# Expert stage: right half of the down projection computed from float32r high and low parts, with new split buffers, semaphores and steps on the tensor, scalar and vector engines

A Trainium2 kernel in raw Bass, reviewed for correctness before it was run.

## The reference

~~~python
import jax, jax.numpy as jnp
from jax import lax
import numpy as np
D_MODEL = 1024
BATCH = 1
SEQ = 2048
DEPTH = 1
N_META = 16
CONV_WIDTH = 512
CONV_K = 31
N_HEADS = 8
HEAD_DIM = 64
ATTN_WIDTH = N_HEADS * HEAD_DIM
Q_BLOCK = 128
N_GROUPS = 8
EXPERTS_PER_GROUP = 8
N_EXPERTS = N_GROUPS * EXPERTS_PER_GROUP
TOP_K = 2
D_EXPERT = 256
ROW_BLOCK = 256
RMS_EPS = 1e-6
LN_EPS = 1e-5
IN_SPLITS = (2 * CONV_WIDTH, ATTN_WIDTH, ATTN_WIDTH, ATTN_WIDTH, N_HEADS, D_MODEL, D_MODEL)
IN_COLS = sum(IN_SPLITS)
kernel_name = "hybrid_conformer_fox_hmoe_block"
def rmsnorm(x, g):
    xf = x.astype(jnp.float32)
    y = xf * lax.rsqrt(jnp.mean(xf * xf, axis=-1, keepdims=True) + RMS_EPS)
    return (y * g.astype(jnp.float32)).astype(x.dtype)
def layernorm(x, g, b):
    xf = x.astype(jnp.float32)
    mu = jnp.mean(xf, axis=-1, keepdims=True)
    var = jnp.mean(jnp.square(xf - mu), axis=-1, keepdims=True)
    y = (xf - mu) * lax.rsqrt(var + LN_EPS)
    return (y * g.astype(jnp.float32) + b.astype(jnp.float32)).astype(x.dtype)
def conformer_conv(u, dw_w, dw_b, ln_g, ln_b, w_pw, b_pw):
    a = u[..., :CONV_WIDTH] * jax.nn.sigmoid(u[..., CONV_WIDTH:])
    a = lax.conv_general_dilated(a, dw_w[:, None, :], window_strides=(1,),
                                 padding=[(CONV_K - 1, 0)],
                                 dimension_numbers=('NWC', 'WIO', 'NWC'),
                                 feature_group_count=CONV_WIDTH) + dw_b
    a = jax.nn.silu(layernorm(a, ln_g, ln_b))
    return a @ w_pw + b_pw
def forgetting_attention(q, k, v, logf):
    L = q.shape[1]
    c = jnp.cumsum(logf, axis=1).transpose(0, 2, 1)
    scale = HEAD_DIM ** -0.5
    def block(q0, q1):
        t = jnp.arange(q0, q1)
        s = jnp.arange(q1)
        logits = jnp.einsum('bqhd,bkhd->bhqk', q[:, q0:q1], k[:, :q1]).astype(jnp.float32) * scale
        logits = logits + c[:, :, q0:q1, None] - c[:, :, None, :q1]
        logits = jnp.where(s[None, :] <= t[:, None], logits, -jnp.inf)
        p = jax.nn.softmax(logits, axis=-1)
        return jnp.einsum('bhqk,bkhd->bqhd', p.astype(v.dtype), v[:, :q1])
    n_blocks = (L - N_META) // Q_BLOCK
    bounds = [(0, N_META)] + [(N_META + i * Q_BLOCK, N_META + (i + 1) * Q_BLOCK) for i in range(n_blocks)]
    return jnp.concatenate([block(q0, q1) for (q0, q1) in bounds], axis=1)
def hierarchical_moe(xt, w_group, b_group, w_router, b_router, w_gate, w_up, w_down):
    N = xt.shape[0]
    g_logits = (xt @ w_group).astype(jnp.float32) + b_group.astype(jnp.float32)
    g_prob = jax.nn.softmax(g_logits, axis=-1)
    g_idx = jnp.argmax(g_logits, axis=-1).astype(jnp.int32)
    g_w = jnp.take_along_axis(g_prob, g_idx[:, None], axis=1)
    e_logits = ((xt @ w_router).astype(jnp.float32) + b_router.astype(jnp.float32)).reshape(N, N_GROUPS, EXPERTS_PER_GROUP)
    e_logits = jnp.take_along_axis(e_logits, g_idx[:, None, None], axis=1)[:, 0]
    top_l, top_i = lax.top_k(e_logits, TOP_K)
    w = jax.nn.softmax(top_l, axis=-1) * g_w
    A = N * TOP_K
    e_id = (g_idx[:, None] * EXPERTS_PER_GROUP + top_i.astype(jnp.int32)).reshape(A)
    tok = jnp.repeat(jnp.arange(N, dtype=jnp.int32), TOP_K)
    wa = w.reshape(A)
    order = jnp.argsort(e_id)
    se, stok, sw = e_id[order], tok[order], wa[order]
    counts = jnp.zeros((N_EXPERTS,), jnp.int32).at[e_id].add(1)
    start = jnp.cumsum(counts) - counts
    padded = (counts + ROW_BLOCK - 1) // ROW_BLOCK * ROW_BLOCK
    pend = jnp.cumsum(padded)
    pstart = pend - padded
    dest = pstart[se] + jnp.arange(A, dtype=jnp.int32) - start[se]
    n_blocks = -(-A // ROW_BLOCK) + N_EXPERTS
    P = n_blocks * ROW_BLOCK
    buf_tok = jnp.full((P,), N, jnp.int32).at[dest].set(stok)
    buf_w = jnp.zeros((P,), jnp.float32).at[dest].set(sw)
    blk_e = jnp.minimum(jnp.searchsorted(pend, jnp.arange(n_blocks, dtype=jnp.int32) * ROW_BLOCK, side='right'),
                        N_EXPERTS - 1).astype(jnp.int32)
    x_pad = jnp.concatenate([xt, jnp.zeros((1, xt.shape[1]), xt.dtype)], axis=0)
    xin = x_pad[buf_tok].reshape(n_blocks, ROW_BLOCK, xt.shape[1])
    def expert_block(args):
        xb, e = args
        hb = jax.nn.silu(xb @ w_gate[e]) * (xb @ w_up[e])
        return hb @ w_down[e]
    yb = lax.map(expert_block, (xin, blk_e)).reshape(P, xt.shape[1])
    y = yb.astype(jnp.float32) * buf_w[:, None]
    out = jax.ops.segment_sum(y, buf_tok, num_segments=N + 1)[:N]
    return out.astype(xt.dtype)
def setup_inputs(seed: int = 0) -> dict:
    key = jax.random.key(seed)
    ks = jax.random.split(key, 24)
    f32 = jnp.float32
    nrm = lambda k, shape, scale: jax.random.normal(k, shape, f32) * scale
    return {
        "x": nrm(ks[0], (BATCH, SEQ, D_MODEL), 1.0),
        "meta": nrm(ks[1], (N_META, D_MODEL), 1.0),
        "norm1_g": 1.0 + nrm(ks[2], (DEPTH, D_MODEL), 0.02),
        "w_in": nrm(ks[3], (DEPTH, D_MODEL, IN_COLS), D_MODEL ** -0.5),
        "b_in": nrm(ks[4], (DEPTH, IN_COLS), 0.02),
        "dw_w": nrm(ks[5], (DEPTH, CONV_K, CONV_WIDTH), CONV_K ** -0.5),
        "dw_b": nrm(ks[6], (DEPTH, CONV_WIDTH), 0.02),
        "conv_ln_g": 1.0 + nrm(ks[7], (DEPTH, CONV_WIDTH), 0.02),
        "conv_ln_b": nrm(ks[8], (DEPTH, CONV_WIDTH), 0.02),
        "w_conv_out": nrm(ks[9], (DEPTH, CONV_WIDTH, D_MODEL), CONV_WIDTH ** -0.5),
        "b_conv_out": nrm(ks[10], (DEPTH, D_MODEL), 0.02),
        "q_norm_g": 1.0 + nrm(ks[11], (DEPTH, HEAD_DIM), 0.02),
        "k_norm_g": 1.0 + nrm(ks[12], (DEPTH, HEAD_DIM), 0.02),
        "b_forget": jax.random.uniform(ks[13], (DEPTH, N_HEADS), f32, 1.0, 3.0),
        "w_attn_out": nrm(ks[14], (DEPTH, ATTN_WIDTH, D_MODEL), ATTN_WIDTH ** -0.5),
        "w_out": nrm(ks[15], (DEPTH, D_MODEL, D_MODEL), D_MODEL ** -0.5),
        "norm2_g": 1.0 + nrm(ks[16], (DEPTH, D_MODEL), 0.02),
        "w_group": nrm(ks[17], (DEPTH, D_MODEL, N_GROUPS), D_MODEL ** -0.5),
        "b_group": nrm(ks[18], (DEPTH, N_GROUPS), 0.01),
        "w_router": nrm(ks[19], (DEPTH, D_MODEL, N_EXPERTS), D_MODEL ** -0.5),
        "b_router": nrm(ks[20], (DEPTH, N_EXPERTS), 0.01),
        "w_gate": nrm(ks[21], (DEPTH, N_EXPERTS, D_MODEL, D_EXPERT), D_MODEL ** -0.5),
        "w_up": nrm(ks[22], (DEPTH, N_EXPERTS, D_MODEL, D_EXPERT), D_MODEL ** -0.5),
        "w_down": nrm(ks[23], (DEPTH, N_EXPERTS, D_EXPERT, D_MODEL), D_EXPERT ** -0.5),
    }
def reference(x, meta, norm1_g, w_in, b_in, dw_w, dw_b, conv_ln_g, conv_ln_b, w_conv_out, b_conv_out,
              q_norm_g, k_norm_g, b_forget, w_attn_out, w_out, norm2_g, w_group, b_group, w_router,
              b_router, w_gate, w_up, w_down):
    B = x.shape[0]
    h = jnp.concatenate([jnp.broadcast_to(meta[None].astype(x.dtype), (B, N_META, D_MODEL)), x], axis=1)
    L = h.shape[1]
    split_pts = list(np.cumsum(IN_SPLITS)[:-1])
    for l in range(DEPTH):
        xn = rmsnorm(h, norm1_g[l])
        proj = xn @ w_in[l] + b_in[l]
        u_conv, q, k, v, f_logit, gate_c, gate_a = jnp.split(proj, split_pts, axis=-1)
        y_conv = conformer_conv(u_conv, dw_w[l], dw_b[l], conv_ln_g[l], conv_ln_b[l],
                                w_conv_out[l], b_conv_out[l])
        q = rmsnorm(q.reshape(B, L, N_HEADS, HEAD_DIM), q_norm_g[l])
        k = rmsnorm(k.reshape(B, L, N_HEADS, HEAD_DIM), k_norm_g[l])
        v = v.reshape(B, L, N_HEADS, HEAD_DIM)
        logf = jax.nn.log_sigmoid(f_logit.astype(jnp.float32) + b_forget[l].astype(jnp.float32))
        o = forgetting_attention(q, k, v, logf).reshape(B, L, ATTN_WIDTH)
        y_attn = o @ w_attn_out[l]
        merged = jax.nn.sigmoid(gate_c) * y_conv + jax.nn.sigmoid(gate_a) * y_attn
        h = h + merged @ w_out[l]
        hn = rmsnorm(h, norm2_g[l]).reshape(B * L, D_MODEL)
        y_moe = hierarchical_moe(hn, w_group[l], b_group[l], w_router[l], b_router[l],
                                 w_gate[l], w_up[l], w_down[l])
        h = h + y_moe.reshape(B, L, D_MODEL)
    return h[:, N_META:]
_drawn_inputs = setup_inputs
def setup_inputs(seed=0):
    import zlib
    import numpy as np
    out = dict(_drawn_inputs(seed))
    spreads = {}
    factors = {'norm1_g': 3.673,
     'b_in': 2.807,
     'conv_ln_g': 3.786,
     'conv_ln_b': 4.315,
     'b_conv_out': 3.013,
     'q_norm_g': 6.257,
     'k_norm_g': 5.761,
     'norm2_g': 2.751,
     'b_group': 4.077,
     'b_router': 6.298}
    for name, (base, spread) in spreads.items():
        noise = np.random.default_rng([zlib.crc32(name.encode()), seed]).standard_normal(out[name].shape)
        drawn = base * np.exp(spread * noise) if base else spread * noise
        out[name] = __import__('jax').numpy.asarray(drawn.astype(out[name].dtype))
    for name, factor in factors.items():
        out[name] = (out[name] * factor).astype(out[name].dtype)
    return out
~~~

## The kernel before

This version passed the check below.

Parts that the change does not touch are left out, as marked.

~~~python
from contextlib import ExitStack
import concourse.bass as bass
import concourse.mybir as mybir
from concourse.alu_op_type import AluOpType as ALU
F32 = mybir.dt.float32
F32R = mybir.dt.float32r
BF16 = mybir.dt.bfloat16
I32 = mybir.dt.int32
U32 = mybir.dt.uint32
ACT = mybir.ActivationFunctionType
AX = mybir.AxisListType
P = 128
D = 1024
DC = D // P
SEQ = 2048
META = 16
L = META + SEQ
NT = SEQ // P
CW = 512
CT = CW // P
TAPS = 31
HEADS = 8
HD = 64
PAIRS = HEADS // 2
GROUPS = 8
PER_GROUP = 8
EXPERTS = GROUPS * PER_GROUP
DE = 256
RMS_EPS = 1e-6
LN_EPS = 1e-5
PAD = P - META
KT = NT + 1
KCOLS = KT * P
COL_Q = 2 * CW
COL_K = COL_Q + HEADS * HD
COL_V = COL_K + HEADS * HD
COL_F = COL_V + HEADS * HD
COL_G = COL_F + HEADS
CHUNKS = [(0, 412), (412, 412), (824, 412), (1236, 414), (1650, 414)]
XCHUNKS = [(META + 512 * i, 512) for i in range(SEQ // 512)]
TAP_SLOTS = 32
def register_waits(sem):
# ... lines 43 to 50 left out
    return wait
def raw(ap):
    return ap.bitcast(F32)
def pair_matmuls(pe, out, lhs, rhs, first, last):
    pe.matmul(out, lhs[0], rhs[0], start=first, stop=False)
    pe.matmul(out, lhs[0], rhs[1], start=False, stop=False)
    return pe.matmul(out, lhs[1], rhs[0], start=False, stop=last)
def stage_project(nc, x, meta, norm1_g, w_in, b_in, dw_w, dw_b, q_norm_g, k_norm_g, b_forget,
                  conv_d, gate_d, qk_d, v_d, decay_d):
    with ExitStack() as ctx:
        def sb(name, shape, dt=F32):
            return ctx.enter_context(nc.sbuf_tensor("project_" + name, shape, dt))
        def sem(name):
            return nc.alloc_semaphore("project_" + name)
# ... lines 65 to 85 left out
        bank = ctx.enter_context(nc.psum_tensor("project_bank", [P, 8, 512], F32))
# ... lines 87 to 128 left out
        LATER_FIRST = [CHUNKS[i] for i in (1, 2, 3, 0, 4)]
        FRONT_CHUNKS = [LATER_FIRST, LATER_FIRST, XCHUNKS, XCHUNKS, XCHUNKS, XCHUNKS]
        N_FRONT, N_QK, N_V = 6 * CT, 2 * PAIRS, PAIRS
        FRONT_COUNT = [sum(len(c) - 1 for c in FRONT_CHUNKS[:j]) for j in range(7)]
        QK_COUNT = CT * FRONT_COUNT[6]
        V_COUNT = QK_COUNT + 4 * N_QK
        F_COUNT = V_COUNT + 4 * N_V
        XN = [0, 1]
        XIN = [3, 4]
# ... lines 138 to 205 left out
        def _(pool):
# ... lines 207 to 238 left out
            def split_w(n, b, loads, width=P):
# ... lines 240 to 243 left out
                nc.gpsimd.tensor_tensor(w_lo[:, b, :, 0:width], w_raw[:, b, :, 0:width],
                                        raw(w_hi[:, b, :, 0:width]), ALU.subtract).then_inc(w_split, 1)
            with pool.Fori(0, CT) as ct:
                for j in range(6):
# ... lines 248 to 256 left out
        def _(pe):
# ... lines 258 to 287 left out
            BESIDE = {8: (0, range(0, 3)), 9: (0, range(3, 6)), 10: (0, range(6, 8)),
# ... lines 289 to 340 left out
        def _(act):
# ... lines 342 to 350 left out
            def tokens_hi(t, b, rows):
                wait(act, xn_turned, t + 1)
                col = t * P + META if rows == P else 0
                nc.scalar.activation(xnT_hi[:, :, bass.ds(col, rows)],
                                     bank[:, 4 + 2 * b:6 + 2 * b, :].rearrange("p b (c t) -> p (b c) t", t=P)[:, :, 0:rows],
                                     ACT.Copy).then_inc(xn_hi_ready, 1)
            square_tokens(0, 0, 1, P)
            with act.Fori(0, NT // 2 - 1) as it:
# ... lines 359 to 388 left out
            def pair_tile(it, b):
# ... lines 390 to 395 left out
                def high_of(g):
                    at, size = CHUNKS[g % 5]
                    wait(act, qn_ready, it * 10 + (g + 1))
                    nc.scalar.activation(work[:, 1 + 2 * (g // 5 % 2), at:at + size].bitcast(F32R),
                                         work[:, 0, at:at + size], ACT.Copy).then_inc(q_hi_ready, 1)
                first = isinstance(it, int) and it * 2 + b == 0
                last = isinstance(it, int) and it * 2 + b == N_QK - 1
# ... lines 403 to 424 left out
            with act.Fori(0, N_V // 2) as it:
                for b in range(2):
# ... lines 427 to 433 left out
                    for g in range(5):
# ... lines 435 to 437 left out
                        nc.scalar.activation(
                            value_half(b, 4 * g, tiles, 0).bitcast(F32R),
                            bank[:, 5 + r, 0:tiles * P].rearrange("p (t h e) -> p t h e", h=2, e=HD),
                            ACT.Copy).then_inc(v_hi_ready, 1)
                    wait(act, v_lo_ready, it * 10 + (5 * b + 5 + 2))
                    act.dma_start(v_d[it * 2 + b], work[:, 1 + 2 * b:3 + 2 * b, :].rearrange("p s n -> p (s n)"))\
# ... lines 444 to 457 left out
        def _(dve):
# ... lines 459 to 480 left out
            def tokens_lo(t, b, rows):
                dve.wait_ge(xn_hi_ready, t + 1)
                dst = bass.ds(t * P + META if rows == P else 0, rows)
                nc.vector.tensor_tensor(xnT_lo[:, :, dst],
                                        bank[:, 4 + 2 * b:6 + 2 * b, :].rearrange("p b (c t) -> p (b c) t", t=P)[:, :, 0:rows],
                                        raw(xnT_hi[:, :, dst]), ALU.subtract).then_inc(xn_lo_ready, 1)
            scale_tokens(0, 0, P)
            with dve.Fori(0, NT // 2 - 1) as it:
# ... lines 489 to 538 left out
            def pair_tile(it, b):
                def low_of(g):
# ... lines 541 to 543 left out
                    nc.vector.tensor_tensor(work[:, slot + 1, at:at + size].bitcast(F32R),
                                            work[:, 0, at:at + size], work[:, slot, at:at + size],
                                            ALU.subtract).then_inc(q_lo_ready, 1)
                dve.wait_ge(qk_stored[b], it * 32 + 16)
                for i, (at, size) in enumerate(CHUNKS):
# ... lines 549 to 567 left out
            with dve.Fori(0, N_V // 2) as it:
                for b in range(2):
                    for g in range(5):
# ... lines 571 to 573 left out
                        nc.vector.tensor_tensor(
                            value_half(b, 4 * g, tiles, 1).bitcast(F32R),
                            bank[:, 5 + r, 0:tiles * P].rearrange("p (t h e) -> p t h e", h=2, e=HD),
                            value_half(b, 4 * g, tiles, 0), ALU.subtract).then_inc(v_lo_ready, 1)
            for s in v_stored:
                dve.wait_ge(s, 16 + 16 * (N_V // 2))
# ... lines 580 to 594 left out
            nc.vector.tensor_tensor_scan(work[0:HEADS, 4, 0:L], work[0:HEADS, 2, 0:L], work[0:HEADS, 3, 0:L],
                                         0.0, ALU.mult, ALU.subtract).then_inc(f_vec, 1)
def stage_attend(nc, qk_d, v_d, decay_d, o_d, inv_d):
    with ExitStack() as ctx:
        def sb(name, shape, dt=F32):
            return ctx.enter_context(nc.sbuf_tensor("attend_" + name, shape, dt))
        def sem(name):
            return ctx.enter_context(nc.semaphore("attend_" + name))
        wait = register_waits(sem)
        ORDER = [i for j in range(NT // 2) for i in (NT - 1 - j, j)]
        UNITS = 2 * NT
        TILE = [ORDER[u % NT] for u in range(UNITS)]
        N_GROUP = [-(-(i + 2) // 4) for i in TILE]
        FIRST = [sum(N_GROUP[:u]) for u in range(UNITS + 1)]
        PAIR_GROUPS = FIRST[-1]
        AHEAD = 3
        LAG = 2
        BUF = 4
        GROUP = [(u, g) for u in range(UNITS) for g in range(N_GROUP[u])]
# ... lines 614 to 630 left out
        s_bank = ctx.enter_context(nc.psum_tensor("attend_s_bank", [P, 3, 512], F32))
        t_bank = ctx.enter_context(nc.psum_tensor("attend_t_bank", [P, 3, 512], F32))
        o_bank = ctx.enter_context(nc.psum_tensor("attend_o_bank", [P, 2, 512], F32))
# ... lines 634 to 648 left out
        block = ctx.enter_context(nc.Block())
        def before(it, j):
            return it * PAIR_GROUPS + (max(0, j - 2) + 1)
        def over_pairs(eng, start, pair):
# ... lines 653 to 719 left out
        def _(pe):
# ... lines 721 to 723 left out
            def score(it, u, g):
                h, j = u // NT, FIRST[u] + g
                if u % NT == 0 and g == 0:
                    pe.wait_ge(head_loaded[h], it * 112 + 112)
                pe.wait_ge(s_read, before(it, j))
                a, e, ba, be = columns(u, g)
                out = s_bank[:, j % 3, ba:be]
# ... lines 731 to 737 left out
            def turn(it, u, g):
                j = FIRST[u] + g
                if g == 0:
                    pe.wait_ge(exp_done, it * UNITS + (u + 3))
                pe.wait_ge(lo_done, before(it, j))
                for t in range(4 * g, min(4 * g + 4, TILE[u] + 2)):
                    m = nc.tensor.transpose(t_bank[:, j % 3, (t % 4) * P:(t % 4 + 1) * P],
# ... lines 745 to 779 left out
            pe.wait_ge(lo_done, PAIRS * PAIR_GROUPS + 1)
            nc.tensor.transpose(t_bank[:, 0, 0:P], inv_sum[:, :], ident[:, :]).then_inc(inv_done, 1)
        @block.scalar
        def _(act):
# ... lines 784 to 799 left out
            def high(it, u, g):
                j = FIRST[u] + g
                n = min(4, TILE[u] + 2 - 4 * g)
                act.wait_ge(pv_done, before(it, j))
                wait(act, turned, it * PAIR_GROUPS + (j + 2))
                nc.scalar.activation(pT[:, j % 3, 0:n, 0, :],
                                     t_bank[:, j % 3, 0:n * P].rearrange("p (t q) -> p t q", q=P), ACT.Copy)\
                  .then_inc(hi_done, 1)
            def take_output(it, m):
                act.wait_ge(o_added, it * UNITS + (2 * m + 2))
                wait(act, pv_done, it * PAIR_GROUPS + (FIRST[2 * m + 2] + 1))
                nc.scalar.activation(o_raw[:, m % 2, :], o_bank[:, m % 2, :], ACT.Copy).then_inc(o_read, 1)
            def start():
                exponentials(0, 0)
# ... lines 814 to 825 left out
        def _(dve):
# ... lines 827 to 842 left out
            def low_part(it, u, g):
# ... lines 844 to 846 left out
                nc.vector.tensor_tensor(pT[:, j % 3, 0:n, 1, :],
                                        t_bank[:, j % 3, 0:n * P].rearrange("p (t q) -> p t q", q=P),
                                        raw(pT[:, j % 3, 0:n, 0, :]), ALU.subtract).then_inc(lo_done, 1)
            def start():
                for u in range(AHEAD):
# ... lines 852 to 867 left out
def stage_merge(nc, conv_ln_g, conv_ln_b, w_conv_out, b_conv_out, w_attn_out,
                conv_d, gate_d, o_d, inv_d, merged_d):
    TC = SEQ // 512
    W_CHUNKS = 2 * CT
    with ExitStack() as ctx:
        def sb(name, shape, dt=F32):
            return ctx.enter_context(nc.sbuf_tensor("merge_" + name, shape, dt))
        def sem(name):
            return ctx.enter_context(nc.semaphore("merge_" + name))
# ... lines 877 to 897 left out
        stat_bank = ctx.enter_context(nc.psum_tensor("merge_stat_bank", [P, 2, 512], F32))
        y_bank = ctx.enter_context(nc.psum_tensor("merge_y_bank", [P, 2, 2, 512], F32))
# ... lines 900 to 1012 left out
        def _(pool):
# ... lines 1014 to 1021 left out
            def product(c, t):
                b = t % 2
                wait(pool, m_hi_ready, c * DC + (t + 1))
                nc.gpsimd.tensor_tensor(m_pair[:, b, 1, :].bitcast(F32R), prod_c[:, b, :], m_pair[:, b, 0, :],
                                        ALU.subtract).then_inc(m_lo_ready, 1)
            prepare(0, 5)
            over_chunks(pool, prepare, product)
# ... lines 1029 to 1063 left out
        def _(act):
            for s in m_stored:
                act.sem_inc(s, 32)
            def high(k):
                wait(act, w_loaded[k % 2], 16 * (k // 2 + 1))
                nc.scalar.activation(w_hi[:, k, :], w_raw[:, k % 2, :], ACT.Copy).then_inc(w_hi_ready, 1)
            wait(act, consts_ready, 2)
            wait(act, param_loaded, 48)
            def prepare(c, piece, overlapped=True):
# ... lines 1073 to 1088 left out
                elif piece == 5:
                    wait(act, silu_done, c + 1)
                    nc.scalar.activation(in_hi[:, c & 1, 0:CT, :], conv[:, :, :], ACT.Copy).then_inc(s_hi_ready, 1)
            def product(c, t):
                b = t % 2
# ... lines 1094 to 1106 left out
        def _(dve):
# ... lines 1108 to 1116 left out
            def prepare(c, piece, overlapped=True):
                if piece == 0:
                    wait(dve, mean_done, c + 1)
                    nc.vector.tensor_tensor(centred_sb[:, :, :], conv[:, :, :], over_channels(stat_bank[:, 0, :]),
                                            ALU.subtract).then_inc(centred, 1)
                elif piece == 2:
                    wait(dve, ln_root_ready, c + 1)
# ... lines 1124 to 1128 left out
                elif piece == 5:
                    wait(dve, s_hi_ready, c + 1)
                    nc.vector.tensor_tensor(in_lo[:, c & 1, 0:CT, :], conv[:, :, :],
                                            raw(in_hi[:, c & 1, 0:CT, :]), ALU.subtract).then_inc(s_lo_ready, 1)
                if overlapped:
                    for heads_piece in {1: (0, 1), 2: (2,), 3: (3,)}.get(piece, ()):
# ... lines 1135 to 1159 left out
EMPTY = 1 << 24
MORE_JOBS = 32
def stage_route(nc, x, norm2_g, w_out, w_group, b_group, w_router, b_router,
                merged_d, h_d, hn_d, table_d, jobs_d, weight_d, first_weights):
    CHUNK = 4
    NC = NT // CHUNK
    R = GROUPS + EXPERTS
    with ExitStack() as ctx:
        def sb(name, shape, dt=F32):
            return ctx.enter_context(nc.sbuf_tensor("route_" + name, shape, dt))
        def sem(name):
            return ctx.enter_context(nc.semaphore("route_" + name))
# ... lines 1172 to 1220 left out
        h_bank = ctx.enter_context(nc.psum_tensor("route_h_bank", [P, 2, 2, 512], F32))
        t_bank = ctx.enter_context(nc.psum_tensor("route_t_bank", [P, 2, 512], F32))
        r_bank = ctx.enter_context(nc.psum_tensor("route_r_bank", [P, 512], F32))
        s_bank = ctx.enter_context(nc.psum_tensor("route_s_bank", [P, 512], F32))
# ... lines 1225 to 1260 left out
        STEPS, EXP_STEP = 32, 21
# ... lines 1262 to 1264 left out
        hn_tiles = hn_d.rearrange("(t p) d -> t p d", p=P)
        def over_chunks(eng, tile, tail, after):
            for j in range(CHUNK):
                tile(0, j)
# ... lines 1269 to 1281 left out
        def _(sp):
            def load_tile(n, b):
                wait(sp, h_ready, n + 1)
                sp.dma_start(raw(m_hi[:, b, :, :]), merged_d[n, :, :, 0, :]).then_inc(in_loaded[b], 16)
                sp.dma_start(raw(m_lo[:, b, :, :]), merged_d[n, :, :, 1, :]).then_inc(in_loaded[b], 16)
                sp.dma_start(x_sb[:, b, :], x_tiles[n]).then_inc(in_loaded[b], 16)
            for k in range(DC):
# ... lines 1289 to 1351 left out
        def _(pe):
# ... lines 1353 to 1375 left out
            def tail(c, part, behind):
# ... lines 1377 to 1391 left out
                elif part == 3 and behind:
                    pe.wait_ge(both_ready, c + 1)
                    for j in range(CHUNK):
                        out = r_bank[:, j * EXPERTS:(j + 1) * EXPERTS]
                        nc.tensor.matmul(out, earlier[:, :], both16[:, j, :], start=True, stop=False)
                        m = nc.tensor.matmul(out, ones16[:, :], seen16[:, j, :], start=False, stop=True)
                    m.then_inc(rank_done, 1)
            over_chunks(pe, tile, tail, turn)
            pe.wait_ge(final_step, 1)
            nc.tensor.matmul(s_bank[0:EXPERTS, 0:1], both16[:, 0, :], ones16[:, 0:1], start=True, stop=True)\
              .then_inc(counts_done, 1)
            pe.wait_ge(final_step, 4)
            nc.tensor.matmul(r_bank[0:MORE_JOBS, 0:EXPERTS], extra16[:, :], earlier[0:EXPERTS, 1:EXPERTS + 1],
                             start=True, stop=True).then_inc(counts_done, 1)
        @block.scalar
        def _(act):
            for s in stored:
                act.sem_inc(s, 32)
            for k in range(DC):
                wait(act, w_loaded[k % 4], 16 * (k // 4 + 1))
                nc.scalar.activation(w_hi[:, k, :], w_raw[:, k % 4, :], ACT.Copy).then_inc(w_hi_ready, 1)
            wait(act, r_loaded, 32)
            nc.scalar.activation(r_hi[:, :, :], r_raw[:, :, :], ACT.Copy).then_inc(w_hi_ready, 1)
            wait(act, param_loaded, 48)
            def high(c, j):
                n = c * CHUNK + j
                wait(act, hn_turned, n + 1)
                nc.scalar.activation(hnT_hi[:, :, j * P:(j + 1) * P],
                                     t_bank[:, :, :].rearrange("p b (c t) -> p (b c) t", t=P), ACT.Copy)\
                  .then_inc(hn_hi_ready, 1)
            def tile(c, j):
# ... lines 1423 to 1453 left out
        def _(dve):
            dve.sem_inc(h_ready, 2)
            dve.sem_inc(hn_lo_ready, 1)
            for k in range(DC):
                wait(dve, w_hi_ready, k + 1)
                nc.vector.tensor_tensor(w_lo[:, k, :], w_raw[:, k % 4, :], raw(w_hi[:, k, :]), ALU.subtract)\
                  .then_inc(w_ready, 1)
            wait(dve, w_hi_ready, DC + 1)
            nc.vector.tensor_tensor(r_lo[:, :, :], r_raw[:, :, :], raw(r_hi[:, :, :]), ALU.subtract)\
              .then_inc(w_ready, 1)
            wait(dve, param_loaded, 48)
            wait(dve, consts_ready, 11)
            def lower(c, j):
                n = c * CHUNK + j
                wait(dve, hn_hi_ready, n + 1)
                nc.vector.tensor_tensor(hnT_lo[:, :, j * P:(j + 1) * P],
                                        t_bank[:, :, :].rearrange("p b (c t) -> p (b c) t", t=P),
                                        raw(hnT_hi[:, :, j * P:(j + 1) * P]), ALU.subtract).then_inc(hn_lo_ready, 1)
            def tile(c, j):
                n = c * CHUNK + j
# ... lines 1474 to 1500 left out
            def choose(c):
# ... lines 1502 to 1519 left out
                first_max(groups, s(0), e(1))
                step(v.tensor_tensor(e(0), groups, wide(s(0)), ALU.subtract))
                p64 = product64[:, :, :]
                step(v.tensor_tensor(p64.rearrange("p t (g j) -> p t g j", j=PER_GROUP), experts,
# ... lines 1524 to 1529 left out
                first_max(e(4), s(2), e(5))
                step(v.tensor_tensor(s(5), s(2), s(1), ALU.subtract))
                for k in range(2):
                    mark = onehot[:, k, :, :].rearrange("p t (g j) -> p t g j", j=PER_GROUP)
# ... lines 1534 to 1597 left out
            final(v.tensor_reduce(job_f[:, 1:2], ended[:, 1, :], AX.X, ALU.max), 8)
            final(v.tensor_tensor(job_f[:, 2:3], lane[:, :], job_f[:, 1:2], ALU.subtract), 9)
            final(v.tensor_scalar(job_f[:, 3:4], job_f[:, 2:3], float(P), float(P), ALU.mult, ALU.add), 10)
            v.tensor_copy(job[:, 0:1], job_f[:, 0:1]).then_inc(final_step, 1)
            v.tensor_copy(job[:, 1:2], job_f[:, 3:4]).then_inc(final_step, 1)
            v.tensor_copy(job_count[:, :], r_bank[0:1, EXPERTS - 1:EXPERTS]).then_inc(final_step, 1)
class ExpertWeights:
    def __init__(self, ctx, nc, w_gate, w_up, w_down):
        self.sources = w_gate, w_up, w_down
        self.gate_up = ctx.enter_context(nc.sbuf_tensor("weights_gate_up", [P, 2, 2, DC, DE], F32))
        self.down = ctx.enter_context(nc.sbuf_tensor("weights_down", [P, 2, DE // P, D], F32))
        self.gate_up_loaded = [ctx.enter_context(nc.semaphore(f"weights_gate_up_loaded{b}")) for b in range(2)]
        self.down_loaded = [ctx.enter_context(nc.semaphore(f"weights_down_loaded{b}")) for b in range(2)]
# ... lines 1611 to 1614 left out
    def load_down(self, eng, b, e):
        eng.dma_start(self.down[:, b, :, :], self.sources[2][e].rearrange("(p c) n -> p c n", c=DE // P))\
           .then_inc(self.down_loaded[b], 16)
def stage_experts(nc, weights, hn_d, table_d, jobs_d, y_d):
    HC = DE // P
    KH = DC // 2
    LISTS = 8
    with ExitStack() as ctx:
        def sb(name, shape, dt=F32):
            return ctx.enter_context(nc.sbuf_tensor("experts_" + name, shape, dt))
        def sem(name):
            return ctx.enter_context(nc.semaphore("experts_" + name))
        wait = register_waits(sem)
        gu_raw = weights.gate_up
        gu_hi = sb("gu_hi", [P, 2, 2, DC, DE], F32R)
        gu_lo = sb("gu_lo", [P, 2, 2, DC, DE], F32R)
        down_raw = weights.down
        rows = sb("rows", [P, 2, D])
        xT_hi = sb("xT_hi", [P, 2, DC, P], F32R)
        xT_lo = sb("xT_lo", [P, 2, DC, P], F32R)
        silu = sb("silu", [P, DE])
        hidden = sb("hidden", [P, 2, DE])
        hT = sb("hT", [P, 2, HC, P])
        y_sb = sb("y_sb", [P, 2, D])
        table = sb("table", [P, EXPERTS], I32)
        columns = sb("columns", [P, MORE_JOBS + 1], I32)
        job_sb = sb("job_sb", [1, 2 + 2 * MORE_JOBS], I32)
        from_row = sb("from_row", [P, 2], I32)
        to_row = sb("to_row", [P, 2], I32)
        ident = sb("ident_e", [P, P])
        gu_bank = ctx.enter_context(nc.psum_tensor("experts_gu_bank", [P, 2, 512], F32))
        x_bank = ctx.enter_context(nc.psum_tensor("experts_x_bank", [P, 2, 512], F32))
        y_bank = ctx.enter_context(nc.psum_tensor("experts_y_bank", [P, 2, 2, 512], F32))
        consts_ready = sem("consts_ready_e")
        table_loaded = sem("table_loaded")
        jobs_loaded = sem("jobs_loaded")
        gu_loaded = weights.gate_up_loaded
        down_loaded = weights.down_loaded
        columns_loaded = sem("columns_loaded")
        rows_loaded = [sem("rows_loaded0"), sem("rows_loaded1")]
        index_ready = sem("index_ready")
        x_turned = sem("x_turned")
        x_hi_ready = sem("x_hi_ready")
        x_lo_ready = sem("x_lo_ready")
        gu_hi_ready = sem("gu_hi_ready")
        gu_lo_ready = sem("gu_lo_ready")
        gu_done = sem("gu_done")
        silu_ready = sem("silu_ready")
        hidden_ready = sem("hidden_ready")
        hidden_turned = sem("hidden_turned")
        hT_ready = sem("hT_ready")
        down_done = sem("down_done")
        y_ready = sem("y_ready")
        to_row_ready = sem("to_row_ready")
        y_scattered = [sem("y_scattered0"), sem("y_scattered1")]
        y_free = sem("y_free")
        pair_passed = {name: sem(f"pair_passed_{name}") for name in ("SP", "Pool", "PE", "Activation", "DVE")}
        block = ctx.enter_context(nc.Block())
        table_rows = table_d.rearrange("(r e) o -> r (e o)", e=EXPERTS)
        def over_first_jobs(eng, step):
            for n in range(4):
                step(n, n % 2, n // 2, min(n, 3), 2)
            with eng.Fori(2, EXPERTS // 2 - 1) as q:
                for b in range(2):
                    step(q * 2 + b, b, q, 3, 2)
            step(EXPERTS - 2, 0, EXPERTS // 2 - 1, 3, 1)
        def over_further_jobs(eng, parts):
# ... lines 1682 to 1710 left out
        def _(sp):
# ... lines 1712 to 1716 left out
            def load_down(n, b, e):
                wait(sp, down_done, n + 1)
                weights.load_down(sp, b, e)
            load_gate_up(2, 0, 2)
# ... lines 1721 to 1749 left out
        def _(pool):
# ... lines 1751 to 1765 left out
            def scatter(n, b):
                wait(pool, to_row_ready, n + 1)
                wait(pool, y_ready, n + 3)
                pool.indirect_dma_start(
                    out=y_d, out_offset=bass.IndirectOffsetOnAxis(ap=to_row[:, b:b + 1], axis=0),
                    in_=y_sb[:, b, :], in_offset=None,
                    bounds_check=2 * SEQ - 1, oob_is_err=False).then_inc(y_scattered[b], 16)
            def scattered(b, q):
                wait(pool, y_scattered[b], q * 16 + 16)
                pool.sem_inc(y_free, 1)
            def step(n, b, q, before, after):
                if after == 2:
                    gather(n + 2, b)
                if before >= 2:
                    scatter(n - 2, b)
                if before >= 3:
                    scattered(1 - b, q + (b - 2))
            gather(0, 0)
# ... lines 1784 to 1794 left out
            for b in range(2):
                wait(pool, y_scattered[b], ((count + (1 - b)) & even) * 8 + 8 * EXPERTS)
        @block.tensor
        def _(pe):
            pe.sem_inc(x_turned, 2)
            pe.sem_inc(gu_done, 2)
            pe.sem_inc(down_done, 2)
            pe.sem_inc(hidden_turned, 2)
            pe.wait_ge(consts_ready, 3)
            def turn_rows(n, b, q):
# ... lines 1805 to 1807 left out
                for c in range(DC):
                    m = nc.tensor.transpose(x_bank[:, c // 4, (c % 4) * P:(c % 4 + 1) * P], by_chunk[:, c, :],
                                            ident[:, :])
                m.then_inc(x_turned, 1)
            def gate_up(n, b, half):
                pe.wait_ge(gu_lo_ready, n * 2 + (5 + half))
                if half == 0:
                    pe.wait_ge(x_lo_ready, n + 2)
                for c in range(KH * half, KH * (half + 1)):
                    m = pair_matmuls(nc.tensor, gu_bank[:, b, :], (xT_hi[:, b, c, :], xT_lo[:, b, c, :]),
                                     (gu_hi[:, b, :, c, :], gu_lo[:, b, :, c, :]), c == 0, c == DC - 1)
                if half:
                    m.then_inc(gu_done, 1)
            def turn_hidden(n, b):
                pe.wait_ge(hidden_ready, n + 2)
                by_chunk = hidden[:, b, :].rearrange("t (p c) -> t c p", c=HC)
                for c in range(HC):
                    m = nc.tensor.transpose(gu_bank[:, b, c * P:(c + 1) * P], by_chunk[:, c, :], ident[:, :])
                m.then_inc(hidden_turned, 1)
            def down(n, b, q):
                pe.wait_ge(down_loaded[b], q * 16 + 16)
                pe.wait_ge(hT_ready, n + 1)
                pe.wait_ge(y_ready, n + 1)
                for half in range(2):
                    cols = slice(512 * half, 512 * (half + 1))
                    for c in range(HC):
                        m = nc.tensor.matmul(y_bank[:, b, half, :], hT[:, b, c, :], down_raw[:, b, c, cols],
                                             start=c == 0, stop=c == HC - 1)
                m.then_inc(down_done, 1)
            def step(n, b, q, before, after):
                if after >= 1:
                    turn_rows(n + 1, 1 - b, q + b)
                gate_up(n, b, 0)
                if before >= 1:
                    turn_hidden(n - 1, 1 - b)
                gate_up(n, b, 1)
                if before >= 1:
                    down(n - 1, 1 - b, q + (b - 1))
            turn_rows(0, 0, 0)
            over_first_jobs(pe, step)
            turn_hidden(EXPERTS - 2, 0)
            down(EXPERTS - 2, 0, EXPERTS // 2 - 1)
            def further_products(n, b, q):
                gate_up(n, b, 0)
                gate_up(n, b, 1)
                turn_hidden(n, b)
            over_further_jobs(pe, [(False, further_products), (True, turn_rows), (False, down)])
        @block.scalar
        def _(act):
            act.sem_inc(hidden_ready, 1)
            def high_gate_up(n, b, q, half):
                if half == 0:
                    wait(act, gu_loaded[b], q * 32 + 32)
                    wait(act, gu_done, n + 1)
                cut = slice(KH * half, KH * (half + 1))
                nc.scalar.activation(gu_hi[:, b, :, cut, :], gu_raw[:, b, :, cut, :], ACT.Copy)\
                  .then_inc(gu_hi_ready, 1)
            def high_x(n, b):
                wait(act, x_turned, n + 3)
                wait(act, gu_done, n + 1)
                nc.scalar.activation(xT_hi[:, b, :, :], x_bank[:, :, :].rearrange("p k (c t) -> p (k c) t", t=P),
                                     ACT.Copy).then_inc(x_hi_ready, 1)
            def gate(n, b):
                wait(act, gu_done, n + 3)
                wait(act, hidden_ready, n + 1)
                nc.scalar.activation(silu[:, :], gu_bank[:, b, 0:DE], ACT.Silu).then_inc(silu_ready, 1)
            def take_hidden(n, b):
                wait(act, hidden_turned, n + 3)
                wait(act, down_done, n + 1)
                nc.scalar.activation(hT[:, b, :, :], gu_bank[:, b, 0:DE].rearrange("p (c t) -> p c t", t=P),
                                     ACT.Copy).then_inc(hT_ready, 1)
            def take_y(n, b):
                wait(act, down_done, n + 3)
                wait(act, y_free, n + 1)
                nc.scalar.activation(y_sb[:, b, :], y_bank[:, b, :, :].rearrange("p k n -> p (k n)"), ACT.Copy)\
                  .then_inc(y_ready, 1)
            def step(n, b, q, before, after):
                if before >= 1:
                    gate(n - 1, 1 - b)
                if before >= 2:
                    take_y(n - 2, b)
                if after >= 1:
                    high_x(n + 1, 1 - b)
                    high_gate_up(n + 1, 1 - b, q + b, 0)
                if before >= 1:
                    take_hidden(n - 1, 1 - b)
                if after >= 1:
                    high_gate_up(n + 1, 1 - b, q + b, 1)
            act.sem_inc(y_ready, 2)
            high_gate_up(0, 0, 0, 0)
            high_gate_up(0, 0, 0, 1)
            high_x(0, 0)
            over_first_jobs(act, step)
            gate(EXPERTS - 2, 0)
            take_y(EXPERTS - 3, 1)
            take_hidden(EXPERTS - 2, 0)
            take_y(EXPERTS - 2, 0)
            def further_weights(n, b, q):
                for half in range(2):
                    high_gate_up(n, b, q, half)
            def further_hidden(n, b, q):
                gate(n, b)
                take_hidden(n, b)
            over_further_jobs(act, [(True, further_weights), (False, further_hidden),
                                    (True, lambda n, b, q: high_x(n, b)), (False, lambda n, b, q: take_y(n, b))])
        @block.vector
        def _(dve):
            dve.sem_inc(x_lo_ready, 1)
            dve.sem_inc(gu_lo_ready, 4)
            def index(n, b, entries):
                wait(dve, x_turned, n + 1)
                nc.vector.tensor_scalar(from_row[:, b:b + 1], entries, 1, None, ALU.arith_shift_right)\
                  .then_inc(index_ready, 1)
            def lower_gate_up(n, b, half):
                wait(dve, gu_hi_ready, n * 2 + (1 + half))
                cut = slice(KH * half, KH * (half + 1))
                nc.vector.tensor_tensor(gu_lo[:, b, :, cut, :], gu_raw[:, b, :, cut, :],
                                        raw(gu_hi[:, b, :, cut, :]), ALU.subtract).then_inc(gu_lo_ready, 1)
            def lower_x(n, b):
                wait(dve, x_hi_ready, n + 1)
                nc.vector.tensor_tensor(xT_lo[:, b, :, :], x_bank[:, :, :].rearrange("p k (c t) -> p (k c) t", t=P),
                                        raw(xT_hi[:, b, :, :]), ALU.subtract).then_inc(x_lo_ready, 1)
            def times_up(n, b):
                wait(dve, silu_ready, n + 1)
                wait(dve, hidden_turned, n + 1)
                nc.vector.tensor_tensor(hidden[:, b, :], silu[:, :], gu_bank[:, b, DE:2 * DE], ALU.mult)\
                  .then_inc(hidden_ready, 1)
            def take_list(n, b, entries):
                wait(dve, y_free, n + 1)
                nc.vector.tensor_copy(to_row[:, b:b + 1], entries).then_inc(to_row_ready, 1)
            def list_of(n):
                return table[:, n:n + 1] if isinstance(n, int) else table[:, bass.ds(n, 1)]
            def step(n, b, q, before, after):
                if before >= 1:
                    times_up(n - 1, 1 - b)
                if after >= 2:
                    index(n + 2, b, list_of(n + 2))
                if before >= 2:
                    take_list(n - 2, b, list_of(n - 2))
                if after >= 1:
                    lower_x(n + 1, 1 - b)
                    lower_gate_up(n + 1, 1 - b, 0)
                    lower_gate_up(n + 1, 1 - b, 1)
            wait(dve, table_loaded, 16)
            index(0, 0, list_of(0))
            index(1, 1, list_of(1))
            lower_gate_up(0, 0, 0)
            lower_gate_up(0, 0, 1)
            lower_x(0, 0)
            over_first_jobs(dve, step)
            times_up(EXPERTS - 2, 0)
            take_list(EXPERTS - 3, 1, list_of(EXPERTS - 3))
            take_list(EXPERTS - 2, 0, list_of(EXPERTS - 2))
            def further_list(n):
                j = n - EXPERTS
                return columns[:, j:j + 1] if isinstance(j, int) else columns[:, bass.ds(j, 1)]
            def further_weights(n, b, q):
                index(n, b, further_list(n))
                for half in range(2):
                    lower_gate_up(n, b, half)
            def further_rows(n, b, q):
                take_list(n, b, list_of(n) if isinstance(n, int) and n < EXPERTS else further_list(n))
            over_further_jobs(dve, [(True, further_weights), (False, lambda n, b, q: times_up(n, b)),
                                    (True, lambda n, b, q: lower_x(n, b)), (False, further_rows)])
def stage_combine(nc, h_d, y_d, weight_d, out):
    BUFS = 4
    with ExitStack() as ctx:
        def sb(name, shape, dt=F32):
            return ctx.enter_context(nc.sbuf_tensor("combine_" + name, shape, dt))
        def sem(name):
            return ctx.enter_context(nc.semaphore("combine_" + name))
# ... lines 1979 to 2029 left out
def hybrid_block(nc, x, meta, norm1_g, w_in, b_in, dw_w, dw_b, conv_ln_g, conv_ln_b, w_conv_out, b_conv_out,
                 q_norm_g, k_norm_g, b_forget, w_attn_out, w_out, norm2_g, w_group, b_group, w_router,
                 b_router, w_gate, w_up, w_down, out):
    def scratch(name, shape, dt=F32):
        return nc.dram_tensor(name, shape, dt)[:]
# ... lines 2035 to 2060 left out
_INS = ["x", "meta", "norm1_g", "w_in", "b_in", "dw_w", "dw_b", "conv_ln_g", "conv_ln_b", "w_conv_out",
        "b_conv_out", "q_norm_g", "k_norm_g", "b_forget", "w_attn_out", "w_out", "norm2_g", "w_group",
        "b_group", "w_router", "b_router", "w_gate", "w_up", "w_down"]
_OUTS = [((1, SEQ, D), "float32")]
def kernel(**inputs):
# ... lines 2066 to 2071 left out
    for name in _INS:
        a = _np.ascontiguousarray(inputs[name])
        arrays[f"in_{name}_dram"] = a
        args.append(nc.dram_tensor(f"in_{name}_dram", a.shape, _mybir.dt.from_np(a.dtype), kind="ExternalInput").ap())
    for i, (shape, dtype) in enumerate(_OUTS):
        dt = _mybir.dt.from_np(_np.dtype(dtype))
        args.append(nc.dram_tensor(f"out_{i}_dram", shape, dt, kind="ExternalOutput").ap())
# ... lines 2079 to 2083 left out
~~~

## The change

For the first 63 expert jobs, the right 512 output columns of the down projection move from plain fp32 matmuls to three float32r products per contraction chunk. This is the scheme that the gate and up projection already uses. ScalarE rounds the down weights and the transposed hidden activations into `down_hi` and `hT_hi`, and VectorE subtracts to get `down_lo` and `hT_lo`. TensorE then combines them in `down_right_split`. The left half and the further jobs keep the fp32 path through `hT` and `down_raw`, so the extra split work is spread over engines that are already pipelined one job behind.

~~~diff
--- before.py
+++ after.py
@@ -1634,8 +1634,12 @@
         xT_lo = sb("xT_lo", [P, 2, DC, P], F32R)
         silu = sb("silu", [P, DE])
         hidden = sb("hidden", [P, 2, DE])
         hT = sb("hT", [P, 2, HC, P])
+        hT_hi = sb("hT_hi", [P, 2, HC, P], F32R)
+        hT_lo = sb("hT_lo", [P, 2, HC, P], F32R)
+        down_hi = sb("down_hi", [P, 2, HC, 512], F32R)
+        down_lo = sb("down_lo", [P, 2, HC, 512], F32R)
         y_sb = sb("y_sb", [P, 2, D])
         table = sb("table", [P, EXPERTS], I32)
         columns = sb("columns", [P, MORE_JOBS + 1], I32)
         job_sb = sb("job_sb", [1, 2 + 2 * MORE_JOBS], I32)
@@ -1662,8 +1666,12 @@
         silu_ready = sem("silu_ready")
         hidden_ready = sem("hidden_ready")
         hidden_turned = sem("hidden_turned")
         hT_ready = sem("hT_ready")
+        hT_hi_ready = sem("hT_hi_ready")
+        hT_lo_ready = sem("hT_lo_ready")
+        down_hi_ready = sem("down_hi_ready")
+        down_lo_ready = sem("down_lo_ready")
         down_done = sem("down_done")
         y_ready = sem("y_ready")
         to_row_ready = sem("to_row_ready")
         y_scattered = [sem("y_scattered0"), sem("y_scattered1")]
@@ -1823,8 +1831,21 @@
                 by_chunk = hidden[:, b, :].rearrange("t (p c) -> t c p", c=HC)
                 for c in range(HC):
                     m = nc.tensor.transpose(gu_bank[:, b, c * P:(c + 1) * P], by_chunk[:, c, :], ident[:, :])
                 m.then_inc(hidden_turned, 1)
+            def down_right_split(n, b, q):
+                pe.wait_ge(down_loaded[b], q * 16 + 16)
+                pe.wait_ge(hT_ready, n + 1)
+                pe.wait_ge(y_ready, n + 1)
+                for c in range(HC):
+                    nc.tensor.matmul(y_bank[:, b, 0, :], hT[:, b, c, :], down_raw[:, b, c, 0:512],
+                                     start=c == 0, stop=c == HC - 1)
+                pe.wait_ge(down_lo_ready, n + 1)
+                pe.wait_ge(hT_lo_ready, n + 1)
+                for c in range(HC):
+                    m = pair_matmuls(nc.tensor, y_bank[:, b, 1, :], (hT_hi[:, b, c, :], hT_lo[:, b, c, :]),
+                                     (down_hi[:, b, c, :], down_lo[:, b, c, :]), c == 0, c == HC - 1)
+                m.then_inc(down_done, 1)
             def down(n, b, q):
                 pe.wait_ge(down_loaded[b], q * 16 + 16)
                 pe.wait_ge(hT_ready, n + 1)
                 pe.wait_ge(y_ready, n + 1)
@@ -1841,13 +1862,13 @@
                 if before >= 1:
                     turn_hidden(n - 1, 1 - b)
                 gate_up(n, b, 1)
                 if before >= 1:
-                    down(n - 1, 1 - b, q + (b - 1))
+                    down_right_split(n - 1, 1 - b, q + (b - 1))
             turn_rows(0, 0, 0)
             over_first_jobs(pe, step)
             turn_hidden(EXPERTS - 2, 0)
-            down(EXPERTS - 2, 0, EXPERTS // 2 - 1)
+            down_right_split(EXPERTS - 2, 0, EXPERTS // 2 - 1)
             def further_products(n, b, q):
                 gate_up(n, b, 0)
                 gate_up(n, b, 1)
                 turn_hidden(n, b)
@@ -1875,8 +1896,18 @@
                 wait(act, hidden_turned, n + 3)
                 wait(act, down_done, n + 1)
                 nc.scalar.activation(hT[:, b, :, :], gu_bank[:, b, 0:DE].rearrange("p (c t) -> p c t", t=P),
                                      ACT.Copy).then_inc(hT_ready, 1)
+            def high_down(n, b, q):
+                wait(act, down_loaded[b], q * 16 + 16)
+                wait(act, down_done, n + 1)
+                nc.scalar.activation(down_hi[:, b, :, :], down_raw[:, b, :, 512:1024], ACT.Copy)\
+                  .then_inc(down_hi_ready, 1)
+            def high_hidden(n, b):
+                wait(act, hidden_turned, n + 3)
+                wait(act, down_done, n + 1)
+                nc.scalar.activation(hT_hi[:, b, :, :], gu_bank[:, b, 0:DE].rearrange("p (c t) -> p c t", t=P),
+                                     ACT.Copy).then_inc(hT_hi_ready, 1)
             def take_y(n, b):
                 wait(act, down_done, n + 3)
                 wait(act, y_free, n + 1)
                 nc.scalar.activation(y_sb[:, b, :], y_bank[:, b, :, :].rearrange("p k n -> p (k n)"), ACT.Copy)\
@@ -1887,10 +1918,14 @@
                 if before >= 2:
                     take_y(n - 2, b)
                 if after >= 1:
                     high_x(n + 1, 1 - b)
+                if before >= 1:
+                    high_down(n - 1, 1 - b, q + (b - 1))
+                if after >= 1:
                     high_gate_up(n + 1, 1 - b, q + b, 0)
                 if before >= 1:
+                    high_hidden(n - 1, 1 - b)
                     take_hidden(n - 1, 1 - b)
                 if after >= 1:
                     high_gate_up(n + 1, 1 - b, q + b, 1)
             act.sem_inc(y_ready, 2)
@@ -1899,8 +1934,10 @@
             high_x(0, 0)
             over_first_jobs(act, step)
             gate(EXPERTS - 2, 0)
             take_y(EXPERTS - 3, 1)
+            high_down(EXPERTS - 2, 0, EXPERTS // 2 - 1)
+            high_hidden(EXPERTS - 2, 0)
             take_hidden(EXPERTS - 2, 0)
             take_y(EXPERTS - 2, 0)
             def further_weights(n, b, q):
                 for half in range(2):
@@ -1926,8 +1963,16 @@
             def lower_x(n, b):
                 wait(dve, x_hi_ready, n + 1)
                 nc.vector.tensor_tensor(xT_lo[:, b, :, :], x_bank[:, :, :].rearrange("p k (c t) -> p (k c) t", t=P),
                                         raw(xT_hi[:, b, :, :]), ALU.subtract).then_inc(x_lo_ready, 1)
+            def low_down(n, b):
+                wait(dve, down_hi_ready, n + 1)
+                nc.vector.tensor_tensor(down_lo[:, b, :, :], down_raw[:, b, :, 512:1024], raw(down_hi[:, b, :, :]),
+                                        ALU.subtract).then_inc(down_lo_ready, 1)
+            def low_hidden(n, b):
+                wait(dve, hT_hi_ready, n + 1)
+                nc.vector.tensor_tensor(hT_lo[:, b, :, :], gu_bank[:, b, 0:DE].rearrange("p (c t) -> p c t", t=P),
+                                        raw(hT_hi[:, b, :, :]), ALU.subtract).then_inc(hT_lo_ready, 1)
             def times_up(n, b):
                 wait(dve, silu_ready, n + 1)
                 wait(dve, hidden_turned, n + 1)
                 nc.vector.tensor_tensor(hidden[:, b, :], silu[:, :], gu_bank[:, b, DE:2 * DE], ALU.mult)\
@@ -1945,8 +1990,12 @@
                 if before >= 2:
                     take_list(n - 2, b, list_of(n - 2))
                 if after >= 1:
                     lower_x(n + 1, 1 - b)
+                if before >= 1:
+                    low_down(n - 1, 1 - b)
+                    low_hidden(n - 1, 1 - b)
+                if after >= 1:
                     lower_gate_up(n + 1, 1 - b, 0)
                     lower_gate_up(n + 1, 1 - b, 1)
             wait(dve, table_loaded, 16)
             index(0, 0, list_of(0))
@@ -1955,8 +2004,10 @@
             lower_gate_up(0, 0, 1)
             lower_x(0, 0)
             over_first_jobs(dve, step)
             times_up(EXPERTS - 2, 0)
+            low_down(EXPERTS - 2, 0)
+            low_hidden(EXPERTS - 2, 0)
             take_list(EXPERTS - 3, 1, list_of(EXPERTS - 3))
             take_list(EXPERTS - 2, 0, list_of(EXPERTS - 2))
             def further_list(n):
                 j = n - EXPERTS
~~~

## The check

The check is the build for the chip, then a run in the instruction-level simulator with its race detector on. The run must end, and the outputs must be finite and agree with the reference within bounds. The ways it can end:

A. it passes
B. a data race: two accesses to the same memory (SBUF, PSUM or DRAM) that nothing orders, a PSUM bank conflict among them
C. a semaphore race: a wait that different increments can meet, or an increment or clear that is not ordered with a wait and can change what the wait sees
D. deadlock or hang: instructions wait on each other for ever, whether the build finds the cycle, the simulator stops, or the run times out
E. NaN or inf turns up in an output or on the way
F. wrong values: finite, but they differ from the reference by more than the check allows
G. a read of memory that was never written or still holds another tile's data, or an access out of bounds
H. the build refuses the kernel: no space, an operand or instruction that the hardware rules do not allow, or a check of the builder such as low-precision accumulation
I. the chip stops the program with an error

## The review, before the run

**PSUM bank `gu_bank[:, b]` (most risk).** `turn_hidden(n)` leaves the transposed hidden rows in columns 0 to 255 of one 2 KiB bank. That bank now has three readers.
- ScalarE runs `high_hidden`, then `take_hidden` straight after it. Both wait only on `hidden_turned >= n + 3` and `down_done >= n + 1`, so the second starts with its waits already met.
- VectorE runs `low_hidden`, which reads `gu_bank[:, b, 0:DE]` after `wait(dve, hT_hi_ready, n + 1)`.

`hT_hi_ready` is incremented by `high_hidden`, the first of the two ScalarE reads. No wait relates `take_hidden` to `low_hidden` in either direction: VectorE never waits on `hT_ready`, and ScalarE never waits on `hT_lo_ready` before `take_hidden`.

The overlap is real. VectorE reaches `low_hidden` after `low_down`, whose input `high_down` comes before a 2048-element `high_gate_up` on ScalarE. VectorE is therefore probably parked on `hT_hi_ready`. When it fires, both engines stream 256 columns of the same bank on all four quadrants.

The bytes are only read, so this is no ordinary data race. But the Trainium skill's page "PSUM — Partial Sum Buffer" counts a ScalarE read beside a VectorE read of one bank and quadrant as a collision that returns wrong data.

The visible older pairs are chained and leave no second ScalarE read of the bank in flight. `high_x` is followed by `lower_x`, and `gate` by `times_up` through `silu_ready`. This pair breaks that pattern on all 63 jobs.

**The next writer of that bank.** `gate_up(n+2, b, 0)` follows `down_right_split(n)` in PE order. That function waits on both `hT_ready` and `hT_lo_ready`, so all three readers are finished. Safe.

**`down_hi`, `down_lo`, `hT_hi`, `hT_lo`.** `down_done` starts at 2 and reaches m+3 after job m. `down_done >= n + 1` therefore means job n-2, the last user of slot b, is done. The VectorE writes follow transitively through the `_hi_ready` waits. Safe.

**`down_raw` reload.** SP waits `down_done >= n + 1`. Job n-2's completion follows `down_lo_ready`, which follows `down_hi_ready`, so the two new readers have finished. Safe.

**Counts.** Each new semaphore has one producer and rises once per job for n = 0..62. All its waits are n+1, and job 62 is covered by the three epilogues. Further jobs use the old `down`, which waits on none of the new semaphores. The `q + (b - 1)` argument of `high_down` matches that of the down step: for b = 0, job n-1 is in slot 1 of trip q-1. Safe.

**Deadlock.**
- In step n, PE `turn_hidden(n-1)` needs `times_up(n-1)`, which is first on VectorE.
- `high_hidden(n-1)` needs `turn_hidden(n-1)`, and `low_hidden(n-1)` needs `high_hidden(n-1)`.
- - `gate_up(n)` needs step n-1's `lower_x` and `lower_gate_up`.
- In the epilogue, `take_y(61)` needs `down(61)` and `scattered(59)`, both produced by step 62.

No cycle found.

**Space.** The visible expert buffers take about 150 KiB per partition. The change adds 2 + 2 + 8 + 8 = 20 KiB, giving about 170 of roughly 208. Four more semaphores are few.

**Shapes and dtypes.** `down_raw[:, b, :, 512:1024]` and `down_hi[:, b, :, :]` are both [128, 2, 512]. The hidden parts are [128, 2, 128]. The F32R outputs and `raw` reads copy the existing pattern. `low_hidden` has one PSUM input, and `low_down` has two SBUF inputs that both start at partition 0. The two output halves accumulate in separate banks with their own start flags. Every new buffer is written before it is read.

**Numerics.** Three high/low products drop only low×low, as in the gate and up projection. Safe.

The place that deserves the least trust is `take_hidden` running on ScalarE beside `low_hidden` on VectorE. What remains uncertain is whether the detector counts a read against a read in one PSUM bank.

A 35%, B 52%, C 2%, D 3%, E 1%, F 2%, G 1%, H 3%, I 1%

Forecast: B.

## The result

The version failed with a data race.

~~~text
PsumBankConflict: PSUM bank conflict (core 0): DVE READ(experts_gu_bank) and the earlier Activation READ(experts_gu_bank) both use PSUM bank 0, partitions 0-31, and nothing orders them: the earlier instruction is Activation instruction #1099 and engine DVE is only synchronized with Activation instructions through #1098. Two engines may not access one 2048-byte PSUM bank within the same 32-partition quadrant at the same time, reads included and whether or not their bytes overlap (here partitions 0-127 on Activation and 0-127 on DVE): the bank is one single-ported RAM per partition and the hardware does not arbitrate. On trn2 the NEFF runs to completion and NRT reports TRAINIUM_NC_ERROR_TYPE_PSUM_COLLISION (NRT_EXEC_COMPLETED_WITH_ERR, code 1004), a colliding read can return corrupted data and a colliding Activation or DVE write is mostly dropped; measured for every pairing of a PE write, an Activation read or write and a DVE read or write in one block, clean across quadrants and across banks. Order the two with a semaphore wait, or put them on different banks. (neuron-cc's scheduler fences such pairs, in a pass concourse does not run; Tile serializes the accesses to each PSUM bank.)
Prior Instruction I-15486 : ACT Activation wait:S[experts_down_done]>=1 out=[dt.float32@experts_hT_set:[[512, 128], [1, 256]]] in=[dt.float32@experts_gu_bank_set:[[1024, 128], [1, 256]], 0, 1, 0] func=ActivationFunctionType.Copy  update:S[experts_hT_ready]++1
Current Instruction I-15912 : DVE TensorTensor wait:S[experts_hT_hi_ready]>=1 out=[dt.float32r@experts_hT_lo_set:[[512, 128], [1, 256]]] in=[dt.float32@experts_gu_bank_set:[[1024, 128], [1, 256]], dt.float32@experts_hT_hi_set:[[512, 128], [1, 256]]] op=AluOpType.subtract  update:S[experts_hT_lo_ready]++1
~~~

## The repair

A later version passed the same check. Against the failing version:

~~~diff
--- before.py
+++ after.py
@@ -1964,18 +1964,19 @@
                 wait(dve, x_hi_ready, n + 1)
                 nc.vector.tensor_tensor(xT_lo[:, b, :, :], x_bank[:, :, :].rearrange("p k (c t) -> p (k c) t", t=P),
                                         raw(xT_hi[:, b, :, :]), ALU.subtract).then_inc(x_lo_ready, 1)
             def low_down(n, b):
                 wait(dve, down_hi_ready, n + 1)
                 nc.vector.tensor_tensor(down_lo[:, b, :, :], down_raw[:, b, :, 512:1024], raw(down_hi[:, b, :, :]),
                                         ALU.subtract).then_inc(down_lo_ready, 1)
             def low_hidden(n, b):
                 wait(dve, hT_hi_ready, n + 1)
+                wait(dve, hT_ready, n + 1)
                 nc.vector.tensor_tensor(hT_lo[:, b, :, :], gu_bank[:, b, 0:DE].rearrange("p (c t) -> p c t", t=P),
                                         raw(hT_hi[:, b, :, :]), ALU.subtract).then_inc(hT_lo_ready, 1)
             def times_up(n, b):
                 wait(dve, silu_ready, n + 1)
                 wait(dve, hidden_turned, n + 1)
                 nc.vector.tensor_tensor(hidden[:, b, :], silu[:, :], gu_bank[:, b, DE:2 * DE], ALU.mult)\
                   .then_inc(hidden_ready, 1)
             def take_list(n, b, entries):
                 wait(dve, y_free, n + 1)
~~~

## Why

**The lines.** On ScalarE, the changed `step` reads one bank twice in a row:

`high_hidden(n - 1, 1 - b)`
`take_hidden(n - 1, 1 - b)`

Both take `gu_bank[:, b, 0:DE]`, and only the first raises `hT_hi_ready`. On VectorE, `low_hidden` reads the same columns of the same bank after one wait:

`wait(dve, hT_hi_ready, n + 1)`

That wait puts `low_hidden` after `high_hidden`. It says nothing about `take_hidden`, which comes one place later on ScalarE and raises `hT_ready`. In the printed code of the failing version only TensorE waits on `hT_ready`.

**Which job.** The prior instruction waits `experts_down_done>=1` and writes `experts_hT_set`. `take_hidden` waits `down_done` for `n + 1`, so n = 0. The current instruction waits `experts_hT_hi_ready>=1`, which is also `n + 1` with n = 0. Job 0 sits in slot 0, so both read the same slot of `gu_bank`, which the message calls PSUM bank 0. They are issued in step 1, where b = 1 and `before` is 1, as work on job n − 1 = 0.

**Order of events.** TensorE turns the hidden rows of job 0 into the bank. ScalarE runs `high_hidden` and `hT_hi_ready` becomes 1. From then on, VectorE may start `low_hidden` while ScalarE starts `take_hidden`.

`take_hidden` waits for the same `hidden_turned` and `down_done` values that `high_hidden` has already met, so nothing holds it back. The tool states this as a count: the earlier read is "Activation instruction #1099", and DVE "is only synchronized with Activation instructions through #1098". This fits #1098 being `high_hidden`. The bytes are only read, but the check counts unordered accesses by two engines to one bank and quadrant as a conflict, "reads included".

The check stopped at this pair. By the code, the same pair has no order in any of the 63 jobs that use the split, 0 to 62.

**The repair.** It is one added line in `low_hidden`:

`wait(dve, hT_ready, n + 1)`

`take_hidden` raises `hT_ready` once per job, when its read of the bank is done, and jobs run in order. A value of n + 1 therefore means that `take_hidden(n)` has finished. Both ScalarE reads of the bank now come before the VectorE read. This is a cure: it supplies the missing order, and the later version passed the same check.

The old `hT_hi_ready` wait stays in place. It still names the producer of `hT_hi`, the other operand of the subtraction.

The added wait closes no cycle. `take_hidden(n)` waits on `hidden_turned` and on `down_done >= n + 1`. With the initial 2, that value needs jobs up to n − 2 only, so it never depends on `low_hidden(n)`. The further jobs also raise `hT_ready`, but only after job 62, and they never call `low_hidden`.

The rest of the change has no part in the fault and is unchanged in the passing version: `down_right_split`, `high_down`, `low_down`, the new buffers and the other waits.

**Not settled.** The message shows that the order is missing. It does not show how many cycles the two reads overlapped. Letting `low_hidden` read the SBUF copy `hT` instead of the bank would also remove the pair, given a wait on `hT_ready`; this was not run.

## On a chip

Yes, it can do harm on a chip. The Trainium skill's page "PSUM — Partial Sum Buffer" reports that a ScalarE read beside a VectorE read of one bank and quadrant raised the collision error on every measured execute, ended with status 1004, and mostly returned wrong data to the colliding readers. Whether these two reads would overlap in time on a chip was not run.

## The review in hindsight

The review was right in letter and place. The deciding step was to list every reader of `gu_bank[:, b]` after `turn_hidden` and ask what each semaphore proves. It saw that "`hT_hi_ready` is incremented by `high_hidden`, the first of the two ScalarE reads", so the wait leaves the second read free. It also checked the other direction, that ScalarE does not wait on `hT_lo_ready` before `take_hidden`.

Its one real weakness is the doubt at the end, "whether the detector counts a read against a read in one PSUM bank", which left 35% on a pass. The check's own list puts a PSUM bank conflict under this letter, and the skill page it cites says that reads against reads collide. Together these supported a firmer forecast.

Its account of VectorE being "probably parked" was not needed. The check asks whether anything orders the two reads, and nothing did.

## What to carry to other kernels

When a change adds a second read of a PSUM bank on one engine, list every other engine's access to that bank and find the semaphore that covers the last read, not the first. A wait that proves the operand is ready does not prove that the bank is free. Two reads by different engines that nothing orders count as a conflict on the same bank and 32-partition quadrant, so "both only read" does not close the question. Even where the second reader needs just the first engine's result, check that something orders it against each of that engine's accesses to the bank, the later ones included.
